# A change to a kernel

A Trainium2 kernel in raw Bass. Each change is traced through the code before it is run; then its result is given, and at the end why.

## The inputs

From the reference program:

~~~python
D_MODEL = 1024
BATCH = 1
SEQ = 1024
DEPTH = 2
GRID_W = 64
CTX_LEN = 256
EPS = 1e-6
NEG = -1e30
Q_BLOCK = 128
ROPE_DIM = 64
ROPE_THETA = 10000.0
A_HEADS = 8
A_KV_HEADS = 2
A_HEAD_DIM = ROPE_DIM
A_WINDOW = 128
B_HEADS = 4
B_HEAD_DIM = ROPE_DIM
C_HEADS = 4
C_Q_RANK = 256
C_KV_RANK = 128
C_NOPE_DIM = 128
C_ROPE_DIM = ROPE_DIM
C_V_DIM = 128
D_HEADS = 8
D_HEAD_DIM = 64
D_WIN_ROWS = 8
D_WIN_COLS = 16
MIX_EVEN = A_HEADS * A_HEAD_DIM + B_HEADS * 2 * B_HEAD_DIM
MIX_ODD = C_HEADS * C_V_DIM + D_HEADS * D_HEAD_DIM
EVEN_SPLITS = (A_HEADS * A_HEAD_DIM, A_KV_HEADS * A_HEAD_DIM, A_KV_HEADS * A_HEAD_DIM, B_HEADS * 2 * B_HEAD_DIM, B_HEADS * 2 * B_HEAD_DIM, B_HEADS * 2 * B_HEAD_DIM, MIX_EVEN)
ODD_SPLITS = (C_Q_RANK, C_KV_RANK, C_ROPE_DIM, D_HEADS * D_HEAD_DIM, D_HEADS * D_HEAD_DIM, D_HEADS * D_HEAD_DIM, MIX_ODD)
IN_EVEN = sum(EVEN_SPLITS)
IN_ODD = sum(ODD_SPLITS)
DEPTH_2 = 1
PLE_DIM = 256
HEAD_DIM = 64
ATTN_WIDTH = D_MODEL // 2
SSM_GROUP = 16
def setup_inputs(seed=0):
    out = dict(first_inputs(seed))
    for name, value in second_inputs(seed + 1).items():
        if name != "x":
            out[name + "_2"] = value
    return out
def setup_inputs(seed=0):
    import zlib
    import numpy as np
    out = dict(_drawn_inputs(seed))
    spreads = {}
    factors = {'ev_norm_g': 8.0,
     'ev_b_ada': 3.395,
     'ev_a_sink': 8.0,
     'ev_b_lambda': 8.0,
     'ev_b_subln_g': 8.0,
     'od_norm_g': 8.0,
     'od_b_ada': 4.978,
     'od_c_q_norm_g': 8.0,
     'od_c_kv_norm_g': 8.0,
     'od_d_rpb': 8.0,
     'final_norm_g': 3.056,
     'mix_norm_2': 8.0,
     'q_norm_2': 8.0,
     'k_norm_2': 8.0,
     'lambda_re_2': 64.0,
     'lambda_im_2': 55.016,
     'log_dt_2': 57.976,
     'b_re_2': 64.0,
     'b_im_2': 64.0,
     'c_re_2': 64.0,
     'c_im_2': 64.0,
     'b_glu_2': 40.836,
     'ple_norm_2': 64.0,
     'p_2': 2.893,
     'w_ple_gate_2': 4.329,
     'w_ple_proj_2': 2.895}
    for name, (base, spread) in spreads.items():
        noise = np.random.default_rng([zlib.crc32(name.encode()), seed]).standard_normal(out[name].shape)
        drawn = base * np.exp(spread * noise) if base else spread * noise
        out[name] = jnp.asarray(drawn.astype(out[name].dtype))
    for name, factor in factors.items():
        out[name] = (out[name] * factor).astype(out[name].dtype)
    return out
~~~

## The kernel

This version passes the check below. Parts that the changes do not touch are left out, as marked.

~~~python
import math
from contextlib import ExitStack
import numpy as np
import concourse.bass as bass
from concourse import mybir
F32 = mybir.dt.float32
ACT = mybir.ActivationFunctionType
ALU = mybir.AluOpType
AX_X = mybir.AxisListType.X
P = 128
D = 1024
KC = D // P
S = 1024
# ... lines 14 to 17 left out
MASKED = -3e30
# ... lines 19 to 26 left out
def shape_constants():
# ... lines 28 to 39 left out
    mult = dilated_multiplicity(delta)
# ... lines 41 to 47 left out
    add = lambda ok: np.where(ok, 0.0, MASKED)
# ... lines 49 to 61 left out
class Ring:
    def __init__(self, tensor, banks, full, drained):
        self.tensor, self.banks, self.full, self.drained = tensor, banks, full, drained
        self.side, self.count, self.total = [], [], {"act": 0, "dve": 0}
# ... lines 66 to 70 left out
    def bank(self, f):
        return self.tensor[:, self.banks[f % len(self.banks)], :]
    def wait_free(self, eng, f):
        if f >= len(self.banks):
            self.wait_drained(eng, f - len(self.banks))
    def wait_full(self, eng, f):
        eng.wait_ge(self.full, f + 1)
    def wait_drained(self, eng, f):
        eng.wait_ge(self.drained[self.side[f]], self.count[f])
    def written(self, ins):
        ins.then_inc(self.full, 1)
    def consumed(self, ins, f):
        ins.then_inc(self.drained[self.side[f]], 1)
def build(nc, io, out):
    x, ctx_in = io["x"][0], io["ctx"][0]
    ctx = ExitStack()
    with ctx:
# ... lines 88 to 107 left out
        RQ = sb("RQ", 16384)
        RW = sb("RW", 2 * 4096)
        RP = sb("RP", 7168)
        RX = sb("RX", 3 * 1024)
        RS = sb("RS", 4 * 512)
        ident = sb("ident", P)
        select = sb("select", 2 * P)
        cond = sb("cond", KC * 32)
# ... lines 116 to 119 left out
        small = sb("small", 344)
        YR = sb("YR", 2 * 512)
# ... lines 122 to 129 left out
        main = Ring(psum, [0, 1, 2, 3, 4], sem("main_full"), {"act": sem("main_read_act"), "dve": sem("main_read_dve")})
        turn = Ring(psum, [5, 6], sem("turn_full"), {"act": sem("turn_read_act"), "dve": sem("turn_read_dve")})
# ... lines 132 to 137 left out
        s_const = sem("const_loaded")
# ... lines 139 to 141 left out
        s_act = sem("act_step")
        s_cond = sem("cond_ready")
# ... lines 144 to 195 left out
        s_lam_in = sem("lambda_sums_ready")
        s_lam = sem("lambda_exponentials_ready")
# ... lines 198 to 215 left out
        sink = cols(8)
        diff_norm = cols(40)
        lam = cols(4)
# ... lines 219 to 272 left out
        def plan_groups(tiles, gain, modulated, by_columns=False):
# ... lines 274 to 276 left out
                g = {"tiles": tiles[at:at + n], "first": xn_count[0] + at, "after": None, "gain": gain, "mod": modulated,
                     "j": 1 if tiles[at] >= NT else 0, "by_columns": by_columns, "fills": [None] * KC, "planned": 0, "side": None}
# ... lines 279 to 281 left out
        def planned(schedule):
            at = {}
            for place, g, n in schedule:
                at.setdefault(place, []).extend((g, k) for k in range(g["planned"], g["planned"] + n))
                g["planned"] += n
            return at
# ... lines 288 to 291 left out
                    xn_group.extend(g["fills"][-1] for _ in g["tiles"])
        def plan_norm(tiles, gain, modulated):
            gs = plan_groups(tiles, gain, modulated)
            jobs = planned([(0, gs[0], KC)])[0]
            number_turns(jobs)
            r = {"kind": "norm", "tiles": [{"t": t, "x": new_x(), "rq": new_rms(), "xn": xn_count[0] + i}
                                           for i, t in enumerate(tiles)], "groups": gs, "jobs": jobs}
# ... lines 299 to 303 left out
        def plan_proj(src, k, ncols, kind, tiles, dst, side="dve", turns=0, lhs=None, gain=None, y=None, turned_by=None,
                      back=False, hooks=None, jobs={}, needs={}):
            n = new_weights(src, k, ncols)
            r = {"kind": kind, "w": n, "dst": dst, "turns": turns, "lhs": lhs or "h", "gain": gain, "y": y, "tiles": [],
                 "back": back}
# ... lines 309 to 322 left out
                r["tiles"].append(j)
# ... lines 324 to 345 left out
        def plan_pairs(kind, pairs, scale, asides=()):
            todo = list(asides)
            for at, u in enumerate(pairs):
# ... lines 349 to 364 left out
                for c in range(n):
                    side = "act" if c % 2 or (n == 3 and c == 2) or kind == "diff" else "dve"
# ... lines 367 to 405 left out
                pairs[-1]["back"] = main.new("dve")
            assert not todo
            return {"kind": kind, "pairs": pairs, "scale": scale, "asides": list(asides)}
# ... lines 409 to 414 stand in the diff
                r["tiles"].append({"t": t, "m": [None, None], "x": new_x(), "xn": xn_count[0] + i, "rq": new_rms(),
                                   "rq2": new_rms() if kind == "final" else None, "at": i, "turned": None})
            r["embedded"] = {}
# ... lines 418 to 422 left out
                r["tiles"][0]["turned"] = [turn.new("dve"), turn.new("act")]
            for i, c in r["order"]:
                if gated_here and c == 0 and i + 1 < len(tiles):
                    r["tiles"][i + 1]["turned"] = [turn.new("dve"), turn.new("act")]
                r["tiles"][i]["m"][c] = weights[ws[c]]["last"] = main.new("dve")
# ... lines 428 to 438 left out
        for j in (0, 2, 1, 3):
            n = new_weights(kview(ada_w[:, j * 512:(j + 1) * 512]), KC, 512, slot=2 + j)
            even_cols["w"].append(n)
# ... lines 442 to 447 stand in the diff
            jobs = planned([(2, gs[1], 4), (3, gs[1], 4), (4, gs[2], 3), (5, gs[2], 3), (6, gs[2], 2)])
            now = {3: [0], 4: [1], 5: [2, 3], 6: [4, 5], 7: [6], 8: [7], 9: [8]}
            r["tiles"] = [{"t": t, "m": main.new("dve"), "hook": None, "jobs": jobs.get(t, []), "now": now.get(t, []),
                           "needs": {4: gs[1], 8: gs[2]}.get(t)} for t in tiles]
            for j in r["tiles"]:
# ... lines 453 to 455 left out
                    r["tiles"][i]["f"] = turn.new("act")
                    r["tiles"][i]["st"] = new_stage(r["tiles"][i]["f"])
                if j["t"] >= 4:
                    number_turns(j["jobs"])
            weights[n]["last"] = r["tiles"][-1]["m"]
# ... lines 461 to 477 left out
            return local + [{"at": at, "k0": S, "w": L, "add": None}], tiles
# ... lines 479 to 502 left out
        stages += [plan_proj(kview(we[:, 2304 + 512 * j:2816 + 512 * j]), KC, 512, "gate", with_ctx, yT[:, 4 * j:4 * j + 4, :],
                             side="act", turns=4, turned_by="both",
                             y=(y_even, 512 * j), gain=(None, "subln")[j]) for j in range(2)]
        first_group = [((4, 1), 0, 2), ((5, 0), 0, 2), ((5, 1), 0, 2), ((6, 0), 0, 2)]
        stages.append(plan_out(io["ev_w_out"][0], with_ctx, yT, None, x_mid, "gated", 1, True,
                               first_group + [((9, 0), 1, 3), ((8, 1), 1, 3), ((9, 1), 1, 2)]))
        out_even = stages[-1]
        wo = io["od_w_in"][0]
        qnT, knT, vm, kpT = q_view(0, 4, 1024), q_view(4096, 4, 1280), q_view(9216, 10, 512), RQ[:, 14336:15616]
        qpT = RX[:, 0:2048].rearrange("p (a b) -> p a b", a=2)
# ... lines 513 to 520 stand in the diff
        wkvb = io["od_c_w_kvb"][0]
        stages.append(plan_direct(kview(wqb), 2, [192 * h for h in range(4)], S, qnT, rhs="cq"))
        stages.append(plan_proj(kview(wqb), 2, 768, "rope_part", tokens, qpT, turns=2, lhs="cq"))
        stages.append(plan_direct(kview(wkvb), 1, [256 * h for h in range(4)], S + L, knT, rhs="ckv"))
        stages.append(plan_proj(kview(wkvb), 1, 1024, "copy", with_ctx, vm, side="act", lhs="ckv"))
# ... lines 526 to 560 left out
        stages += [plan_proj(kview(wo[:, 1984 + 512 * j:2496 + 512 * j]), KC, 512, "gate", tokens, yT2[:, 4 * j:4 * j + 4, :],
                             side="act", turns=4, turned_by="both", y=(y_odd, 512 * j), back=True) for j in range(2)]
        stages.append(plan_out(io["od_w_out"][0], tokens, yT2, x_mid, x_out, "final", 2, False, first_group))
        out_odd = stages[-1]
        gs = out_odd["groups"]
# ... lines 566 to 616 left out
        gs = stages[-1]["groups"]
        out_mix = stages[-1]
        ple = {"kind": "ple", "w": [], "tiles": []}
# ... lines 620 to 623 left out
        for t in tokens:
            fills = [(main.new("act"), main.new("dve")) for _ in range(2)]
            ple["tiles"].append({"t": t, "m": fills, "x": new_x(), "jobs": [turns_ple.get((t, c), []) for c in range(2)],
                                 "needs": {0: gs[0], 4: gs[1]}.get(t)})
            for jobs in ple["tiles"][-1]["jobs"]:
# ... lines 629 to 645 left out
        temp = RS[:, 1536:2048]
# ... lines 647 to 661 left out
        y_stage_of = [j["st"] for s in stages if s["kind"] == "gate" for j in s["tiles"]]
# ... lines 663 to 666 left out
                    for j in s["tiles"]:
# ... lines 668 to 681 left out
        last_norm = all_stages[1]["tiles"][-1]["xn"]
        gates_even_last = [s for s in all_stages if s["kind"] == "gate"][1]["tiles"][-1]["f"]
# ... lines 684 to 694 left out
            t0, n = g["tiles"][0] * P, len(g["tiles"]) * P
# ... lines 696 to 707 left out
        uT = RQ[:, 4096:8192].rearrange("p (g m) -> p g m", g=32)
# ... lines 709 to 711 left out
        xst = [RQ[:, 12288 + 2048 * i:14336 + 2048 * i].rearrange("p (r m) -> p r m", r=16) for i in range(2)]
        locT = RP[:, 0:4096].rearrange("p (g c) -> p g c", g=32)
        ca8 = [RQ[:, 2048 * i:2048 * i + 2048].rearrange("p (r c) -> p r c", r=16) for i in range(2)]
# ... lines 715 to 761 left out
            for i, j in enumerate(ple["tiles"]):
# ... lines 763 to 767 left out
                sp.wait_ge(s_final[r], 32 * len(range(r, len(ple["tiles"]), 3)))
        @block.gpsimd
        def _(gp):
# ... lines 771 to 784 left out
                    turn.wait_full(gp, out_mix["tiles"][i - 3]["turned"][1])
# ... lines 786 to 794 left out
            for st in stages:
                k = st["kind"]
                if k == "norm":
                    for j in st["tiles"]:
# ... lines 799 to 807 left out
                    for i, name in enumerate(("c_re_2", "c_im_2")):
                        c4 = io[name][0].rearrange("(h r t) c n -> h t r c n", h=2, t=2)
                        for half in range(2):
                            for two in range(2):
                                gp.dma_start(c_ordered[i, half, :, :, two, :], c4[half, two]).then_inc(s_order, 16)
# ... lines 813 to 825 left out
                elif k in PAIRS:
# ... lines 827 to 830 left out
                        gp.wait_ge(s_xn, out_odd["tiles"][-1]["xn"] + 1)
# ... lines 832 to 840 left out
                    def build_tables(hp):
# ... lines 842 to 844 left out
                        gp.wait_ge(s_table, table_step(gp.tensor_scalar(rpb_rows, rpb_rows, HD ** 0.5, None, ALU.mult)))
# ... lines 846 to 856 left out
                    def sink_columns(u):
# ... lines 858 to 862 left out
                        gp.tensor_scalar(slots[:, 2 * (u["at"] % 3):2 * (u["at"] % 3) + 2, u["w"]],
                                         sink[:, 2 * u["hp"]:2 * u["hp"] + 2], 1.0, None, ALU.mult).then_inc(s_sink, 1)
# ... lines 865 to 899 left out
                    for j in st["tiles"]:
# ... lines 901 to 907 left out
                elif k in ("gated", "final", "plain"):
# ... lines 909 to 923 left out
                    ts = st["tiles"]
                    gp.wait_ge(s_xn, ts[0]["xn"])
# ... lines 926 to 942 left out
                    for i, j in enumerate(ts):
# ... lines 944 to 948 left out
                        if i + 2 < len(ts):
                            if i >= 1:
                                gp.wait_ge(s_xn, ts[i - 1]["xn"] + 1)
                            load_x(ts[i + 2], src_of(ts[i + 2]))
                elif k == "ssm":
# ... lines 954 to 961 left out
                    for i in range(8):
                        gp.dma_start(locT[16 * i:16 * i + 16, :, 16 * i:P], toeplitz[:, :, 0:P - 16 * i]).then_inc(s_toeplitz, 16)
                    gp.dma_start(b_glu, io["b_glu_2"][0].rearrange("(a n) -> a n", a=1).broadcast_to([P, 512])).then_inc(s_bglu, 16)
                    turn.wait_full(gp, st["ut"][-1])
                    for i in range(2):
                        gp.dma_start(ca8[i], out_weights[i].rearrange("p (r c) -> p r c", r=16)[:, :, 16:144]).then_inc(s_ca_in, 16)
# ... lines 968 to 980 left out
                    load_y_and_gate(out_mix["tiles"][0])
                    gp.dma_start(p_nat, io["p_2"][0, 0].rearrange("(t p) c -> p t c", p=P)).then_inc(s_p, 16)
                    store_gate(st["gates"][12])
                    for j in out_mix["tiles"][1:3]:
# ... lines 985 to 988 left out
                elif k == "ple":
                    ts = st["tiles"]
                    for i, j in enumerate(ts):
                        if i < 3:
                            gp.wait_ge(s_xn, out_mix["tiles"][5 + i]["xn"] + 1)
# ... lines 994 to 997 left out
        def _(pe):
# ... lines 999 to 1004 left out
            def wait_group(g):
                turn.wait_drained(pe, g["fills"][-1])
                turn.wait_drained(pe, g["fills"][-2])
# ... lines 1008 to 1013 left out
                    for i in range(len(g["tiles"])):
# ... lines 1015 to 1017 left out
            pending = []
            later = []
            copied = []
            unturned = None
# ... lines 1022 to 1025 left out
            def turn_stage(st, j):
                pe.wait_ge(s_stage, j["st"] + 1)
                turn.wait_free(pe, j["f"])
                for i in range(st["turns"]):
                    last = pe.transpose(turn.bank(j["f"])[:, i * P:(i + 1) * P],
                                        stage_slot(j["st"])[:, i * P:(i + 1) * P], ident[:, :])
                turn.written(last)
            def ssm_hook(name):
# ... lines 1034 to 1049 left out
                else:
                    pe.wait_ge(s_ca, 1)
                    for q in range(4):
                        fills = prep["tt"][2 * q:2 * q + 2]
                        for f in fills:
                            main.wait_free(pe, f)
                        for r in range(4 * q, 4 * q + 4):
                            cols_r = slice((r % 4) * P, (r % 4 + 1) * P)
                            for j in range(2):
                                for two, f in enumerate(fills):
                                    p64 = slice(64 * two, 64 * two + 64)
# ... lines 1061 to 1096 left out
            def first_modulation(c):
                step = even_cols["steps"][c]
                n, f = step["n"], step["fill"]
                wait_weights(pe, n)
                main.wait_drained(pe, f_cond)
                early.wait_free(pe, f)
                for r in range(2):
                    for g in range(4):
                        kk = 4 * r + g
                        last = pe.matmul(early.bank(f)[32 * g:32 * g + 32, :], cond3[:, kk, :], w_buf(n)[:, kk, :],
                                         start=r == 0, stop=r == 1)
                early.written(last)
                early.wait_drained(pe, f)
                f = step["turned"]
                for b in range(4):
                    last = pe.matmul(early.bank(f)[:, 2 * b:2 * b + 2], mod_part(c)[:, b * P:(b + 1) * P], select3[:, :, 0],
                                     start=True, stop=True)
                early.written(last)
            def first_projection(st):
                n = st["w"]
                g0 = first_norm["groups"][0]
                def products(j, ks):
                    f = j["m"]
                    for kk in ks:
                        if j["t"] == 0:
                            turn.wait_drained(pe, g0["fills"][kk])
# ... lines 1123 to 1127 left out
                pe.wait_ge(s_half, 16)
                for j in st["tiles"][:4]:
                    main.wait_free(pe, j["m"])
# ... lines 1131 to 1139 stand in the diff
                        main.written(products(j, range(4, KC)))
                        turn_groups(j["jobs"])
                    else:
# ... lines 1143 to 1145 left out
                        main.written(products(j, range(KC)))
                    for i in j["now"]:
                        turn_stage(st, st["tiles"][i])
# ... lines 1149 to 1152 left out
            main.written(pe.transpose(main.bank(f_cond)[:, 0:16], cond_rows, ident[0:16, 0:16]))
            pe.wait_ge(s_rows, 16 * N_ROWS)
            main.wait_free(pe, f_vectors)
            main.written(pe.transpose(main.bank(f_vectors)[:, 0:70], vector_rows, ident[0:70, 0:70]))
            pe.wait_ge(s_const, 16 * 3)
            for si, st in enumerate(stages):
# ... lines 1159 to 1164 left out
                elif st is first_proj:
                    first_projection(st)
                    unturned = (st, st["tiles"][-1])
                    later += [(turn, j["f"]) for j in st["tiles"][-2:]] + [(main, st["tiles"][-1]["m"])]
                elif k in ("gated", "final", "plain"):
                    pending += later
                    later.clear()
                    ts = st["tiles"]
# ... lines 1173 to 1178 left out
                                last = pe.transpose(turn.bank(f)[:, b * P:(b + 1) * P], y_tile(j["at"])[:, c0:c0 + P], ident[:, :])
# ... lines 1180 to 1189 left out
                    for i, c in st["order"]:
# ... lines 1191 to 1209 left out
                        main.written(last)
# ... lines 1211 to 1213 left out
                elif k == "direct":
# ... lines 1215 to 1218 left out
                    for e in st["fills"]:
                        main.wait_free(pe, e["m"])
                        kn = weights[n]["k"]
                        for kk in range(kn):
# ... lines 1223 to 1228 stand in the diff
                    n = st["w"]
                    wait_weights(pe, n)
                    for j in st["tiles"]:
# ... lines 1232 to 1245 left out
                        main.written(last)
                        if j["hook"]:
                            ssm_hook(j["hook"])
                        if unturned is not None:
# ... lines 1250 to 1255 stand in the diff
                    if st["turns"]:
# ... lines 1257 to 1265 stand in the diff
                elif k in PAIRS:
                    pending += later
# ... lines 1268 to 1270 left out
                    def scores(u, pieces):
                        for i in range(len(u["qk"])):
                            for pc in pieces:
                                keys = slice(pc["k0"], pc["k0"] + pc["w"])
                                for lane in ((1, 0) if k == "diff" else (0, 1)):
# ... lines 1276 to 1280 left out
                                    if i == len(u["qk"]) - 1:
                                        main.written(last)
# ... lines 1283 to 1288 left out
                        for i, (lane, at, _) in enumerate(ch["tiles"]):
# ... lines 1290 to 1292 left out
                    def pair_values(u, chunks):
# ... lines 1294 to 1296 left out
                        for ch in u["turns"][chunks]:
                            turn.wait_drained(pe, ch["f"])
                            for i, (lane, at, kt) in enumerate(ch["tiles"]):
                                p_t = pair_turned(ch["c"])[:, i * P:(i + 1) * P]
                                vc = u["vc"][lane]
                                first, final = at == 0, at == n_last * P
# ... lines 1303 to 1361 left out
                elif k == "ssm":
# ... lines 1363 to 1373 left out
                    for q, f in enumerate(st["ut"]):
# ... lines 1375 to 1378 left out
                        turn.written(last)
# ... lines 1380 to 1383 left out
                    for q, fills in enumerate(st["send"]):
                        for j, f in enumerate(fills):
                            main.wait_free(pe, f)
                            for r in range(4 * q, 4 * q + 4):
                                for two in range(2):
                                    last = pe.matmul(main.bank(f)[64 * two:64 * two + 64, (r % 4) * P:(r % 4 + 1) * P],
                                                     endT[:, r, j, 64 * two:64 * two + 64], uT[:, 2 * r + two, :],
                                                     start=True, stop=True)
                            main.written(last)
                        gate_job()
                    for _ in range(4):
                        gate_job()
# ... lines 1396 to 1411 stand in the diff
                        turn.wait_free(pe, f)
                        for b in range(4):
                            last = pe.transpose(turn.bank(f)[:, b * P:(b + 1) * P], y_loc[:, s, b * P:(b + 1) * P], ident[:, :])
                        turn.written(last)
                    gate_job()
                    pe.wait_ge(s_wglu, 16)
                    for s, f in enumerate(st["glu"]):
# ... lines 1419 to 1422 left out
                        main.written(last)
# ... lines 1424 to 1428 left out
                    for j in st["tiles"]:
# ... lines 1430 to 1453 left out
        def vector_ssm_prep(dve, st, step, sig, drained, mark):
            tt, ts, stt = dve.tensor_tensor, dve.tensor_scalar, dve.scalar_tensor_tensor
# ... lines 1456 to 1556 left out
        def vector_ssm(dve, st, step, sig, drained, fence, mark):
            tt, ts, stt = dve.tensor_tensor, dve.tensor_scalar, dve.scalar_tensor_tensor
# ... lines 1559 to 1564 left out
            for q, (fr, fi) in enumerate(st["send"]):
                rs = slice(4 * q, 4 * q + 4)
# ... lines 1567 to 1576 left out
                drained(main, tt(vst[0][:, rs, :], vst[0][:, rs, :], ta, A), fr)
                drained(main, tt(vst[1][:, rs, :], vst[1][:, rs, :], tb, B), fi)
# ... lines 1579 to 1605 left out
            sig(last, s_yglu)
        @block.vector
        def _(dve):
            made, latest = {}, [None]
            def sig(ins, s, first=0):
                made[s.name] = made.get(s.name, first) + 1
                ins.then_inc(s, 1)
                latest[0] = (s, made[s.name])
            def fence():
                if latest[0]:
                    dve.wait_ge(*latest[0])
            def step(ins):
                sig(ins, s_dve)
                fence()
            def mark(s):
                fence()
                sig(dve.memset(dummy[:, 0:1], 0.0), s)
# ... lines 1623 to 1643 stand in the diff
                fence()
                c = cos_t[:, t * 64:(t + 1) * 64].unsqueeze(1).broadcast_to([P, heads, 64])
                p3 = ps.rearrange("p (h c) -> p h c", h=heads)
                step_out = tt(st_out.rearrange("p (h c) -> p h c", h=heads), p3, c, ALU.mult)
                p4 = ps.rearrange("p (h a e) -> p h a e", h=heads, a=2)
                t4 = temp[:, 0:64 * heads].rearrange("p (h a e) -> p h a e", h=heads, a=2)
                s4 = sin_t[:, t * 64:(t + 1) * 64].rearrange("p (a e) -> p a e", a=2).unsqueeze(1)
                tt(t4[:, :, :, 0:16], p4[:, :, :, 16:32], s4[:, :, :, 0:16].broadcast_to([P, heads, 2, 16]), ALU.mult)
                last = tt(t4[:, :, :, 16:32], p4[:, :, :, 0:16], s4[:, :, :, 16:32].broadcast_to([P, heads, 2, 16]), ALU.mult)
                if f is None:
                    step(last)
                else:
                    drained(main, last, f)
                    fence()
                return tt(st_out, st_out, temp[:, 0:64 * heads], ALU.add)
# ... lines 1659 to 1663 left out
                    n = len(g["tiles"]) * P
# ... lines 1665 to 1692 left out
            def modulation(a, c):
# ... lines 1694 to 1700 left out
                if a["part"] == "cols":
                    (f,) = step["turned"]
                    if layer == 1 and c == 1:
                        for g in all_stages[1]["groups"]:
                            turn.wait_drained(dve, g["fills"][-1])
# ... lines 1706 to 1733 left out
            def first_modulation(c):
                step = even_cols["steps"][c]
                f, j = step["fill"], step["j"]
                early.wait_full(dve, f)
                drained(early, dve.tensor_copy(mod_part(c), early.bank(f)), f)
                f = step["turned"]
                early.wait_full(dve, f)
                drained(early, tt(modc[:, 4 * j:4 * j + 4, :], early.bank(f)[:, 0:8].rearrange("p (b j) -> p b j", j=2),
                                  bada[0][:, 4 * j:4 * j + 4].unsqueeze(2).broadcast_to([P, 4, 2]), ALU.add), f)
            def first_scales(half):
                fence()
                ks = slice(4 * half, 4 * half + 4)
                for j in range(2):
                    last = stt(sclc[:, j, ks], modc[:, 8 + 4 * half:12 + 4 * half, j], 1.0, ngain[0][:, ks], ALU.add, ALU.mult)
                sig(last, s_scale)
                fence()
            y_g = [0]
            unturned = None
            for si, st in enumerate(stages):
                k = st["kind"]
                if k == "norm":
                    for j in st["tiles"][:4]:
                        norm_tile(j)
                    first_modulation(0)
# ... lines 1758 to 1763 stand in the diff
                    mark(s_mod)
                    mods[0] += 1
                    dve.wait_ge(s_mod, mods[0])
                    normed_groups(st["jobs"][4:])
                    for j in st["tiles"][4:8]:
                        norm_tile(j)
                    dve.wait_ge(s_tabs, 16 * 3)
                elif k in ("gated", "final", "plain"):
                    if k == "final":
                        dve.wait_ge(s_mask, 32)
                    def product(j):
                        i = j["at"]
                        dve.wait_ge(s_yg[i % 3], 48 * (i // 3 + 1))
                        sig(tt(y_tile(i), y_tile(i), gate_tile(i), ALU.mult), s_prod)
# ... lines 1778 to 1780 left out
                        drained(turn, dve.tensor_copy(product_turned(j["at"])[:, 0:4, :].rearrange("p k t -> p (k t)"), turn.bank(f)), f)
                    ts_ = st["tiles"]
# ... lines 1783 to 1786 left out
                    for i, c in st["order"]:
# ... lines 1788 to 1798 left out
                        if k == "plain":
                            drained(main, tt(xt[:, sl], main.bank(f), xt[:, sl], ALU.add), f)
                        else:
                            g0 = D if j["t"] >= NT else 0
                            drained(main, tt(temp, main.bank(f), gate[:, g0 + 512 * c:g0 + 512 * c + 512], ALU.mult), f)
# ... lines 1804 to 1826 left out
                    for j in st["tiles"]:
# ... lines 1828 to 1839 left out
                            norm_tile(first_norm["tiles"][8])
# ... lines 1841 to 1843 left out
                            norm_tile(first_norm["tiles"][9])
                elif k in PROJ:
                    if k == "latent_in":
                        dve.wait_ge(s_rope, 32)
                    for j in st["tiles"]:
                        f, t = j["m"], j["t"]
                        if k in ("copy", "ssm_in"):
                            unturned = None
# ... lines 1852 to 1867 left out
                        else:
# ... lines 1869 to 1889 left out
                            elif k == "latent_in":
                                rs = j["rq"] % 8
# ... lines 1892 to 1905 left out
                            elif k == "qknorm":
                                rs = j["rq"] % 8
# ... lines 1908 to 1918 left out
                        unturned = (st, j) if st["turns"] else None
                        normed_groups(j["jobs"])
                    if unturned is not None and stages[si + 1]["kind"] not in PROJ:
                        if turn.side[unturned[1]["f"]] == "dve":
                            turned(*unturned)
                        unturned = None
                elif k in PAIRS:
# ... lines 1926 to 1931 left out
                    if k == "diff":
                        dve.wait_ge(s_lam, 1)
                        step(tt(lam[:, 2:3], lam[:, 1:2], lam[:, 0:1], ALU.subtract))
                        step(ts(lam[:, 3:4], lam[:, 2:3], -LAM_INIT, None, ALU.add))
                    def minima(u, lane, c):
# ... lines 1937 to 1947 left out
                        add = pc["add"][lane] if k == "grid" and pc["add"] is not None else pc["add"]
                        if add is None:
                            add = zero.broadcast_to([P, pc["w"]])
# ... lines 1951 to 1968 left out
                            n = len(ch["tiles"]) * P
# ... lines 1970 to 1986 left out
                    def pair_y(u):
# ... lines 1988 to 2008 left out
                        drained(main, tt(o, main.bank(u["back"])[:, 0:P].rearrange("p (l c) -> p l c", l=2), r, ALU.mult), u["back"])
# ... lines 2010 to 2058 left out
                elif k == "ssm_prep":
                    vector_ssm_prep(dve, st, step, sig, drained, mark)
                elif k == "ssm":
                    vector_ssm(dve, st, step, sig, drained, fence, mark)
                elif k == "ple":
                    for i, j in enumerate(st["tiles"]):
                        xt = x_slot(j["x"])
                        wait_x(dve, j["x"])
                        for c, (fg, fp) in enumerate(j["m"]):
# ... lines 2068 to 2071 left out
                            drained(main, tt(so, main.bank(fp), so, ALU.mult), fp)
# ... lines 2073 to 2076 left out
        def _(act):
            steps = [0]
            def step(ins):
                steps[0] += 1
                ins.then_inc(s_act, 1)
                act.wait_ge(s_act, steps[0])
            fn = act.activation
            def inverse_rms(rq, n, scale=1.0):
                step(fn(rstd[:, rq % 8, 0:n], ssq[:, rq % 8, 0:n], ACT.Ln, bias=epsc, scale=scale))
                fn(rstd[:, rq % 8, 0:n], rstd[:, rq % 8, 0:n], ACT.Exp, scale=-0.5).then_inc(s_rstd, 1)
# ... lines 2087 to 2095 left out
                    n = len(g["tiles"]) * P
# ... lines 2097 to 2143 left out
                for j in st.get("tiles", []) if st["kind"] in ("latent_in", "qknorm") else []:
# ... lines 2145 to 2164 left out
            load(select[:, :], io["k_select"], s_const)
            load(sink, row(io["ev_a_sink"][0], 8), s_const)
            load(YR[:, 0:256], io["ev_b_lambda"][0].rearrange("(a r) c -> a (r c)", a=1).broadcast_to([P, 256]), s_const)
            act.wait_ge(s_cond, 1)
# ... lines 2169 to 2176 stand in the diff
            other_set = False
            unturned = None
            for si, st in enumerate(stages):
                k = st["kind"]
                if other_set and k not in ("gate", "ssm", "ssm_prep", "ple", "ada", "copy", "ssm_in"):
# ... lines 2182 to 2184 left out
                if k == "norm":
                    for j in st["tiles"][:4]:
                        norm_tile(j)
# ... lines 2188 to 2193 stand in the diff
                    for j in st["tiles"]:
                        if j["t"] < 4:
                            normed_groups(j["jobs"])
                        if j["t"] == 2:
                            norm_tile(first_norm["tiles"][9])
                        for i in j["now"]:
                            turned(st, st["tiles"][i])
                        if j["t"] >= 4:
                            normed_groups(j["jobs"])
                    unturned = (st, st["tiles"][-1])
                elif k in ("gated", "final", "plain"):
                    if k == "gated":
                        act.wait_ge(s_mod, 3)
                    def product_out(j):
                        f = j["turned"][1]
                        turn.wait_full(act, f)
                        turn.consumed(fn(product_turned(j["at"])[:, 4:8, :].rearrange("p k t -> p (k t)"), turn.bank(f), ACT.Copy), f)
                    if st["gated_here"]:
                        product_out(st["tiles"][0])
                    for i, c in st["order"]:
                        j = st["tiles"][i]
                        if st["gated_here"] and c == 0 and i + 1 < len(st["tiles"]):
                            product_out(st["tiles"][i + 1])
# ... lines 2217 to 2240 left out
                elif k in PROJ:
# ... lines 2242 to 2247 left out
                    for j in st["tiles"]:
# ... lines 2249 to 2278 left out
                        unturned = (st, j) if st["turns"] else None
                        normed_groups(j["jobs"])
                    if unturned is not None and stages[si + 1]["kind"] not in PROJ:
                        if turn.side[unturned[1]["f"]] == "act":
                            turned(*unturned)
                        unturned = None
                elif k in PAIRS:
# ... lines 2286 to 2304 left out
                            n = len(ch["tiles"]) * P
                            turn.consumed(fn(pair_turned(ch["c"])[:, 0:n], turn.bank(ch["f"])[:, 0:n], ACT.Copy), ch["f"])
                    def pair_outputs(u):
# ... lines 2308 to 2318 left out
                        fn(pair_out(u["g"]), bank_o[:, 0:P], ACT.Copy).then_inc(s_ot, 1)
                    if k == "diff":
# ... lines 2321 to 2333 left out
                        fn(diff_norm, diff_norm, ACT.Exp, scale=-0.5).then_inc(s_rstd, 1)
# ... lines 2335 to 2352 left out
                elif k == "ssm_prep":
                    act.wait_ge(s_param, 16 * N_PARAM)
                    fn(sp16[3], ldt, ACT.Exp).then_inc(s_a, 1)
# ... lines 2356 to 2359 left out
                    fn(sp16[13], sp16[9], ACT.Sin).then_inc(s_a, 1)
                elif k == "ssm":
# ... lines 2362 to 2374 left out
                    for q, f in enumerate(st["y"]):
                        main.wait_full(act, f)
                        gs = slice(8 * (q // 2) + q % 2, 8 * (q // 2) + 8, 2)
# ... lines 2378 to 2384 left out
                    for s, f in enumerate(st["glu"]):
                        main.wait_drained(act, f)
                        fn(glu_slot(s), glu_slot(s), ACT.Sigmoid).then_inc(s_a, 1)
# ... lines 2388 to 2390 left out
                    for j in st["tiles"]:
# ... lines 2392 to 2411 left out
~~~

## The check

Each version is built for the chip and then run in the instruction-level simulator with its race detector on. The run must end, and the outputs must be finite and agree with the reference within bounds. A version can fail by a data race, a semaphore race, a deadlock, NaN or inf, wrong values, a read of memory that it has not written, or a refusal by the build. The simulator fills memory that was never written with NaN and refuses most reads of bytes that still belong to an earlier tile.

## Change 1, to the kernel above

~~~diff
--- before.py
+++ after.py
@@ -409,6 +409,8 @@
         def plan_out(w_out, tiles, yT, src, dst, kind, gain, modulated, schedule, gated_here=False):
             ws = [new_weights(kview(w_out[:, 512 * j:512 * j + 512]), KC, 512) for j in range(2)]
             gs = plan_groups(tiles, gain, modulated, kind == "gated")
+            for g in gs[1:] if kind == "gated" else ():
+                g["side"] = "act"
             r = {"kind": kind, "w": ws, "yT": yT, "src": src, "dst": dst, "tiles": [], "groups": gs, "gated_here": gated_here,
                  "jobs": planned([(place, gs[g], n) for place, g, n in schedule])}
             for i, t in enumerate(tiles):
@@ -442,6 +444,7 @@
             even_cols["steps"].append({"n": n, "j": j, "fill": early.new("dve"), "turned": early.new("dve")})
         stages += [even_cols, plan_norm(with_ctx, 0, True)]
         first_norm, gs = stages[-1], stages[-1]["groups"]
+        gs[1]["side"] = "act"
         def plan_first(src, tiles, dst):
             n = new_weights(src, KC, 512)
             r = {"kind": "rope", "w": n, "dst": dst, "turns": 4, "lhs": "h", "gain": None, "back": False}
@@ -513,8 +516,7 @@
         cqT = RP[:, 0:2048].rearrange("p (a b) -> p a b", a=2)
         ckvT = RP[:, 2048:3328].rearrange("p (a b) -> p a b", a=1)
         gs = out_even["groups"]
-        gs[2]["side"] = "act"
-        turns_odd = planned([(i, gs[2], 1) for i in range(8)])
+        turns_odd = planned([(i, gs[2], 2 if i == 4 else 1) for i in range(7)])
         stages.append(plan_proj(kview(wo[:, 0:448]), KC, 448, "latent_in", with_ctx, (cqT, ckvT, kpT), turns=4,
                                 jobs=turns_odd, needs={0: gs[1], 8: gs[2]}))
         wqb = io["od_c_w_qb"][0]
@@ -1131,9 +1133,8 @@
                     products(j, range(4))
                     if j["t"] == 0:
                         turn_groups([(g0, 4), (g0, 5)])
-                    if j["t"] == 1:
-                        first_modulation(2)
-                first_modulation(3)
+                    if j["t"] in (1, 2):
+                        first_modulation(j["t"] + 1)
                 wait_weights(pe, n)
                 for j in st["tiles"]:
                     if j["t"] < 4:
@@ -1223,6 +1224,10 @@
                             last = pe.matmul(main.bank(e["m"])[:, 0:e["n"]], w_buf(n)[:, kk, e["c0"]:e["c0"] + P],
                                              src[:, kk, e["t0"]:e["t0"] + e["n"]], start=kk == 0, stop=kk == kn - 1)
                         main.written(last)
+                        if unturned is not None and e is st["fills"][1]:
+                            turn_stage(*unturned)
+                            pending.append((turn, unturned[1]["f"]))
+                            unturned = None
                     later += [(main, e["m"]) for e in st["fills"][-2:]]
                 elif k in PROJ:
                     settle()
@@ -1250,6 +1255,9 @@
                             turn_stage(*unturned)
                         unturned = (st, j) if st["turns"] else None
                         turn_groups(j["jobs"])
+                    if k == "latent_in":
+                        pending.append((turn, st["tiles"][-2]["f"]))
+                        continue
                     if unturned is not None and stages[si + 1]["kind"] not in PROJ:
                         turn_stage(*unturned)
                         unturned = None
@@ -1257,9 +1265,7 @@
                         fs = [(turn, j["f"]) for j in st["tiles"][-2:]] + [(main, st["tiles"][-1]["m"])]
                     else:
                         fs = [(main, st["tiles"][-1]["m"])]
-                    if k == "latent_in":
-                        pending += fs
-                    elif k == "copy":
+                    if k == "copy":
                         copied += fs
                     else:
                         later += fs
@@ -1396,16 +1402,22 @@
                     pe.wait_ge(s_ssm, 1)
                     pe.wait_ge(s_ca_in, 32)
                     pe.wait_ge(s_toeplitz, 16 * 8)
-                    for i, f in enumerate(st["y"]):
-                        q, two = i // 2, i % 2
-                        p64 = slice(64 * two, 64 * two + 64)
-                        main.wait_free(pe, f)
-                        for r in range(4 * q, 4 * q + 4):
-                            o = main.bank(f)[:, (r % 4) * P:(r % 4 + 1) * P]
-                            pe.matmul(o, uT[:, 2 * r + two, :], locT[:, 2 * r + two, :], start=True, stop=False)
+                    for q in range(4):
+                        fills = st["y"][2 * q:2 * q + 2]
+                        rs = range(4 * q, 4 * q + 4)
+                        at = lambda f, r: main.bank(f)[:, (r % 4) * P:(r % 4 + 1) * P]
+                        for two, f in enumerate(fills):
+                            main.wait_free(pe, f)
+                            for r in rs:
+                                pe.matmul(at(f, r), uT[:, 2 * r + two, :], locT[:, 2 * r + two, :], start=r == rs[0], stop=False)
+                        for r in rs:
                             for j in range(2):
-                                last = pe.matmul(o, xst[j][p64, r, :], ca8[j][p64, r, :], start=False, stop=j == 1)
-                        main.written(last)
+                                for two, f in enumerate(fills):
+                                    p64 = slice(64 * two, 64 * two + 64)
+                                    final = r == rs[-1] and j == 1
+                                    last = pe.matmul(at(f, r), xst[j][p64, r, :], ca8[j][p64, r, :], start=False, stop=final)
+                                    if final:
+                                        main.written(last)
                     gate_job()
                     main.wait_drained(pe, st["y"][-1])
                     for s, f in enumerate(st["gt"]):
@@ -1623,21 +1635,23 @@
             def drained(ring, ins, f):
                 sig(ins, ring.drained["dve"])
             tt, ts, stt = dve.tensor_tensor, dve.tensor_scalar, dve.scalar_tensor_tensor
-            sig(dve.memset(cond[:, :], 0.0), s_cond)
             dve.memset(epsc, EPS)
             dve.memset(zero, 0.0)
+            fence()
+            sig(dve.memset(cond[:, :], 0.0), s_cond)
             step(dve.memset(sclc[:, :, :], 0.0))
             step(dve.memset(temp, 0.0))
             main.wait_full(dve, f_vectors)
             drained(main, dve.tensor_copy(vectors, main.bank(f_vectors)[:, 0:70]), f_vectors)
             main.wait_drained(dve, f_vectors)
             step(ts(subg, subg, 1.0 - LAM_INIT, None, ALU.mult))
-            dve.wait_ge(s_const, 16 * 3)
-            lv = YR[:, 0:256].rearrange("p (i c) -> p i c", i=4)
-            step(tt(temp[:, 0:128].rearrange("p (a c) -> p a c", a=2), lv[:, 0:4:2, :], lv[:, 1:4:2, :], ALU.mult))
-            step(dve.tensor_reduce(lam[:, 0:2], temp[:, 0:128].rearrange("p (a c) -> p a c", a=2), AX_X, ALU.add))
-            step(ts(sink, sink, -1.0, None, ALU.mult))
-            mark(s_lam_in)
+            def lambda_sums():
+                dve.wait_ge(s_const, 16 * 3)
+                lv = YR[:, 0:256].rearrange("p (i c) -> p i c", i=4)
+                step(tt(temp[:, 0:128].rearrange("p (a c) -> p a c", a=2), lv[:, 0:4:2, :], lv[:, 1:4:2, :], ALU.mult))
+                step(dve.tensor_reduce(lam[:, 0:2], temp[:, 0:128].rearrange("p (a c) -> p a c", a=2), AX_X, ALU.add))
+                step(ts(sink, sink, -1.0, None, ALU.mult))
+                mark(s_lam_in)
             mods = [0]
             ple_n = 0
             def rope(ps, heads, st_out, t, f=None):
@@ -1758,6 +1772,7 @@
                     first_modulation(1)
                     first_scales(0)
                     normed_groups(st["jobs"][:4])
+                    lambda_sums()
                     first_modulation(2)
                     first_modulation(3)
                     first_scales(1)
@@ -2169,8 +2184,6 @@
             main.wait_full(act, f_cond)
             main.consumed(fn(cond3[:, :, 0:2], main.bank(f_cond)[:, 0:16].rearrange("p (j k) -> p k j", j=2), ACT.Silu), f_cond)
             act.preload_act_table_set("natural_log_exp_and_others")
-            act.wait_ge(s_lam_in, 1)
-            fn(lam[:, 0:2], lam[:, 0:2], ACT.Exp).then_inc(s_lam, 1)
             ada_cols = res = 0
             finals = 0
             ple_n = 0
@@ -2188,6 +2201,8 @@
                     for half in range(2):
                         act.wait_ge(s_scale, half + 1)
                         normed_groups(st["jobs"][4 * half:4 * half + 4])
+                    act.wait_ge(s_lam_in, 1)
+                    fn(lam[:, 0:2], lam[:, 0:2], ACT.Exp).then_inc(s_lam, 1)
                     for j in st["tiles"][4:9]:
                         norm_tile(j)
                 elif st is first_proj:
~~~

### Trace

1. Hunks in order.
   - `plan_out`: for "gated", `gs[1:]` get side "act". Touches turn banks 5, 6 and `turn_read_act`/`turn_read_dve`.
   - First norm: `gs[1]["side"] = "act"`.
   - `turns_odd`: the eight jobs of `gs[2]` move to places 0..6, two of them at 4.
   - PE `first_projection`: `first_modulation(3)` moves before the products of t = 3.
   - PE "direct": a left-over `unturned` is turned after `fills[1]` and appended to `pending`.
   - PE PROJ: "latent_in" appends `tiles[-2]["f"]` and continues; its old `pending += fs` goes.
   - PE ssm `y`: two banks filled together, one `start` per bank, row halves interleaved.
   - DVE: `epsc` and `zero` memsets now precede the cond memset; the lambda sums become a function called later.
   - ACT: the wait on `s_lam_in` and the Exp of `lam` move after the first norm's groups.

2. Sides. Are they set before fills are numbered? `plan_norm` numbers only `gs[0]`'s jobs, then `gs[1]["side"]` is set, and `plan_first` numbers later. In `plan_out` the side is set before `planned(...)`. `wait_group` waits `fills[-1]` and `fills[-2]`; with all eight on ACT, the last count covers the earlier ones, since the Trainium skill (TensorE page) gives ScalarE's queue as strict FIFO. The DVE wait before rewriting modulation columns uses `g["fills"][-1]`, which for an all-ACT group is the last ACT read. Closed.

3. Does ACT-only evacuation lock the first projection? At t = 2 PE writes `m` of tile 2, then turns four jobs through two banks. ACT drains them in `normed_groups(j["jobs"])` before `norm_tile(first_norm["tiles"][9])`. If that norm needs DVE at t = 2 or t = 3, the main fill is written before the t = 3 jobs, so DVE proceeds. ACT then drains the t = 3 jobs and afterwards handles `now` = [0]. No cycle in the printed lines. ACT's modulation data: `act.wait_ge(s_scale, 2)` was passed in the norm stage, and `act.wait_ge(s_mod, 3)` stands at the head of "gated".

4. `turns_odd`: places 0, 1, 2, 3, 5, 6 give six jobs and place 4 gives two, eight in all = KC. The fills are finished before `needs` at t = 8. Closed.

5. `first_modulation(3)` earlier. PE at t = 1 runs step 2 and waits for DVE's early drain; at t = 2 it runs step 3. DVE's order is scales(0), jobs[:4], `lambda_sums`, modulation 2, modulation 3. PE issued the turns for jobs[:4] before this point, and jobs 4 and 5 at t = 0 need only fills 2 and 3 drained. `lambda_sums` waits `s_const` 48, fed by three loads queued on ACT before its norm work. Nothing there waits on tile 3's products. `main` fills 0 and 1 are the cond and vector ones if numbered first, so tiles 0..3 hold banks 2, 3, 4, 0; early's banks are left out, but the earlier order already ran step 3 with all four open. Fewer banks are open now.

6. Deferred turn. Last trip of "latent_in": PE writes `m` of tile 9, turns tile 8's stage, sets `unturned` to tile 9 and continues. The old end-of-stage turn ran only if the next kind is not in PROJ, and the old `pending += fs` included tile 9's turn, so "direct" must lie outside PROJ; ACT therefore still reaches `turned(*unturned)` at the end of latent_in and waits for the turn fill.
   Could PE then be stuck before that turn? Direct fills 0 and 1 reuse the banks of latent tiles 5 and 6 (ten tiles, ring of five, provided no main fill intervenes), which DVE drained before it waits on tile 9. PE writes both, turns tile 9, and ACT is released. Had the point been `fills[5]` it would lock if the engine waiting on tile 9's turn also had to drain direct fill 0; `fills[1]` does not.

7. Are the bytes read by the first direct ready? It reads `cqT`, 1024 tokens, tiles 0..7. The only pending turn is tile 8's. Tile 8's turn fill needs fill f−2 drained, which is tile 6's (no jobs remain at 7 and later), so tile 7's drain must come through tile 8's count. This holds if both are on one side. `latent_in` passes no `turned_by`, so its turns take the default side "act"; only the gates pass `turned_by="both"`. The fill-numbering lines are left out, but these arguments point to ACT for both, and then drain count 8 follows count 7 on a FIFO queue.
   `ckvT` from tile 9 is first used by the direct over `ckvT`, `kpT` later. Before it, rope_part runs `settle()`, and `pending` now holds tile 9's turn. Closed. The dropped main wait on tile 9 is implied, because its stage is made from that bank before the turn. The direct over `ckvT` follows rope_part, whose own end turned its stage, so `unturned` is None there.

8. ssm `y`, PSUM bits. q = 0: fills f0, f1 in two banks. For f0, r = 0 has `start=True`, which clears the bits of the whole 2 KiB bank over all four quadrants (the output has 128 partitions), as the Trainium skill's PSUM page states. r = 1..3 use start False on disjoint columns with clear bits, so they overwrite and set. Then the `xst` products for r = 0..3, j = 0, 1 add. A `start=True` for every r would also have been harmless before the adds of the old order, but in this new order it would have wiped the bits of earlier columns; `start=r == rs[0]` avoids that.
   Does the missing stop on r = 0..2 matter? The same page says `last_mm` has no observable effect. The last matmul of each bank does carry it.

9. ssm `y`, row tiles. `p64` = 0:64 writes only f0's bank and 64:128 only f1's, so two row tiles never target one bank at once. The products of K = 128 occupy all rows and precede both. Signals: for r = rs[-1], j = 1, two = 0 calls `main.written` for f0, then two = 1 for f1, matching the numbering; matmuls complete in program order, so f0's earlier writes are in. Middle trip q = 2: fills 4 and 5 of `y` need `y` fill −1 (an earlier fill) and fill 0 drained, and ACT drains in list order while PE has already written 0..3. No lock. Last trip q = 3 needs `y` fills 1 and 2, both written. The lambda `at` receives f and r as arguments, so no late binding. Each column group still gets the `locT` product plus two state products.

10. Memsets. `fence()` is empty, since `latest[0]` is None. ACT reads `epsc` after `act.wait_ge(s_cond, 1)`. The cond memset follows the `epsc` and `zero` memsets on DVE; with the strict FIFO queue its completion increment covers both. The removed early `s_lam_in` wait was the old cover for `epsc`, and this reorder replaces it. The DRAIN warning of the VectorE page concerns a reader with no semaphore; here ACT waits on one.

11. Lambda sums. `temp` was memset with `step`; the uses in `lambda_sums` are each fenced by `step`. `YR` was loaded by the DMA counted in `s_const`, waited for inside the function. Whether a left-out norm line writes `YR` cannot be seen. ACT Exp waits `s_lam_in` 1; DVE reads `lam` only after `dve.wait_ge(s_lam, 1)` in "diff". DVE does not wait for `s_lam` between, so ACT's later position makes no cycle. PE's own `s_const` wait remains.

12. Weighing. No printed line yields a failure. The riskiest new access is the first direct's read of `cqT` with only tile 8's turn pending, closed by the default ACT side and FIFO completion; next is the shared-bank accumulation, closed by `start=r == rs[0]`. The remaining doubt lies in left-out lines for turn sides and `YR`. The forecast is a pass.

Verdict before the run: it passes the check (chance of passing: 79 in 100).

### Result

The version passed the check. It also gave the right result on a Trainium2 chip.

## Why change 1 passed

A near version failed with a data race:

~~~text
RaceCondition: Single-core race (core 0)
READ(small) without proper synchronization with prior op WRITE(small) which is DVE instruction #2, but this READ is only synchronized with DVE instructions through #1.
Prior Instruction I-11554 : DVE Memset out=[dt.float32@small_set+298:[[344, 128], [1, 1]]] mode=Const constant=897988541 
Current Instruction I-17248 : ACT Activation wait:S[act_step]>=1 out=[dt.float32@small_set+182:[[344, 128], [1, 1]]] in=[dt.float32@small_set+118:[[344, 128], [1, 1]], dt.float32@small_set+298:[[344, 128], [1, 1]], 0.0009765625, 0] func=ActivationFunctionType.Ln  update:S[act_step]++1
~~~

From that version to this one:

~~~diff
--- before.py
+++ after.py
@@ -1636,7 +1636,8 @@
                 sig(ins, ring.drained["dve"])
             tt, ts, stt = dve.tensor_tensor, dve.tensor_scalar, dve.scalar_tensor_tensor
-            sig(dve.memset(cond[:, :], 0.0), s_cond)
             dve.memset(epsc, EPS)
             dve.memset(zero, 0.0)
+            fence()
+            sig(dve.memset(cond[:, :], 0.0), s_cond)
             step(dve.memset(sclc[:, :, :], 0.0))
             step(dve.memset(temp, 0.0))
~~~

The weak place was ACT's first read of `epsc`, the bias of `fn(rstd[...], ssq[...], ACT.Ln, bias=epsc, scale=scale)`. Before the change ACT passed `act.wait_ge(s_lam_in, 1)` ahead of the norms, and that mark came long after the `epsc` memset. The change moves this wait behind the first norm's groups, so the printed ordering left for the early norms is `act.wait_ge(s_cond, 1)`.

In the near version `s_cond` is raised by the cond memset, which comes first, with `dve.memset(epsc, EPS)` behind it. The message names exactly this pair: the DVE memset is instruction #2, and the ACT Ln reads `small` at +298 while synchronized only through #1. The constant 897988541 is the bit pattern of 1e-6, `EPS`.

The passing version puts both memsets before `sig(dve.memset(cond[:, :], 0.0), s_cond)`. The added `fence()` emits nothing, because `latest[0]` is still `None`; the order alone protects. The rule: a semaphore raised by a compute instruction covers that instruction and the earlier compute instructions of that engine, never later ones. The message shows the second half; the skill's strict FIFO for VectorE supports the first.

The other risk, `start=r == rs[0]` with all four column groups open in one bank, follows the skill's whole-bank clearing rule. A version without it is not run.

The trace in hindsight. Step 10 decided it: it named the removed `s_lam_in` wait as the old cover, the reorder as its replacement, and `fence()` as empty. The near run confirms that reading.

Recounted: eight turn jobs over places 0 to 6; direct fills 0 and 1 on the banks of latent tiles 5 and 6, given consecutive fills; `y` fills 6 and 7 needing 1 and 2.

Step 12 ranked the `cqT` read above `epsc`, though step 10 held the sharper risk. Steps 6 and 7 rested on left-out side and fill numbering; "Had the point been `fills[5]` it would lock" also needs the unseen direct drains and is not run. Step 11 left writes to `YR` open. The pass settles these doubts for this version in the simulator; the chip's right result is separate evidence.

To carry over. When a wait is moved later on an engine, list what it covered besides its own data, such as constants set by unsignalled memsets, and check that the remaining earlier wait still covers those writes, as one raised by a compute instruction or drain of the engine that made them, issued after them, does.
